# A change to a kernel

A Trainium2 kernel in raw Bass. Each change is traced through the code before it is run; then its result is given, and at the end why.

## The inputs

From the reference program:

~~~python
D_MODEL = 1024
BATCH = 1
SEQ = 512
DEPTH = 2
N_HEADS = 16
N_KV_HEADS = 2
HEAD_DIM = 64
GROUP = N_HEADS // N_KV_HEADS
ROT_DIM = HEAD_DIM // 4
ROPE_THETA = 500000.0
WINDOW = 128
BLOCK = 128
CONV_CH = D_MODEL // 2
CONV_WIDTH = 31
D_FF = -(-(8 * D_MODEL) // (3 * 256)) * 256
EPS = 1e-6
Q_W = N_HEADS * HEAD_DIM
KV_W = N_KV_HEADS * HEAD_DIM
IN_W = Q_W + 2 * KV_W + 2 * CONV_CH + 2 * D_MODEL
SPLITS = tuple(int(s) for s in np.cumsum([Q_W, KV_W, KV_W, CONV_CH, CONV_CH, D_MODEL])[:])
DEPTH_2 = 1
CHUNK = 128
RET_HEADS = 4
RET_DK = 128
RET_DV = 256
RET_QK_W = RET_HEADS * RET_DK
RET_V_W = RET_HEADS * RET_DV
SGU_GROUPS = 4
SGU_W = 1024
SGU_GW = SGU_W // SGU_GROUPS
D_FF_2 = 2816
CONV_W = 3
ROPE_BASE = 10000.0
IN_SPLITS = (RET_QK_W, RET_QK_W, RET_V_W, RET_V_W, SGU_W, SGU_W, D_MODEL, D_MODEL)
IN_W_2 = sum(IN_SPLITS)
_drawn_inputs = setup_inputs
def setup_inputs(seed=0):
    out = dict(first_inputs(seed))
    for name, value in second_inputs(seed + 1).items():
        if name != "x":
            out[name + "_2"] = value
    return out
def setup_inputs(seed=0):
    import zlib
    import numpy as np
    out = dict(_drawn_inputs(seed))
    spreads = {}
    factors = {'norm_mix': 3.009,
     'q_norm': 8.0,
     'k_norm': 8.0,
     'sinks': 18.089,
     'conv_ln_g': 3.41,
     'conv_ln_b': 3.681,
     'sgu_ln_b_2': 20.338,
     'b_spatial_2': 19.359,
     'conv_b_2': 4.06,
     'sgu_ln_g_2': 5.611,
     'g_post_mix_2': 3.79,
     'g_pre_ffn_2': 3.029,
     'g_post_ffn_2': 4.334}
    for name, (base, spread) in spreads.items():
        noise = np.random.default_rng([zlib.crc32(name.encode()), seed]).standard_normal(out[name].shape)
        drawn = base * np.exp(spread * noise) if base else spread * noise
        out[name] = __import__('jax').numpy.asarray(drawn.astype(out[name].dtype))
    for name, factor in factors.items():
        out[name] = (out[name] * factor).astype(out[name].dtype)
    return out
~~~

## The kernel

This version passes the check below. Parts that the changes do not touch are left out, as marked.

~~~python
# ... lines 1 to 4 stand in the diff
ALU = mybir.AluOpType
ACT = mybir.ActivationFunctionType
F32 = mybir.dt.float32
F32R = mybir.dt.float32r
P = 128
D = 1024
T = 512
KT = D // P
TB = T // P
DEPTH = 2
HEADS, KV_HEADS, HD = 16, 2, 64
QT = HEADS * HD // P
CONV_CH, TAPS = 512, 31
CT = CONV_CH // P
PADW = T + 32
FF = 2816
FT = FF // P
EPS = 1e-6
ROT = HD // 4
RH, DK, DV = 4, 128, 256
SGU_G = 4
# ... lines 26 to 32 stand in the diff
assert sum(map(sum, TAPS_U)) + sum(TAPS_KV) + sum(map(sum, TAPS_Q)) + sum(TAPS_B) == CT * TAPS
WARM = 6
TABLES_DURING = {0: (1, 2), 1: (3,)}
# ... lines 36 to 49 stand in the diff
C_N = 384
A_QN, A_KN, A_SINK, A_CW, A_CB, A_LG, A_LB, A_GF, A_GN = 0, 1, 2, 18, 142, 146, 150, 154, 162
A_N = 170
B_G0, B_GP, B_GF, B_GO, B_DL, B_CV = 0, 8, 16, 24, 32, 40
B_N = B_CV + 8 * FT
class Loops:
# ... lines 56 to 60 left out
        if sem.name not in self.counts:
# ... lines 62 to 64 left out
    def loop(self, start, end):
        key = (self.name, self.n_loops)
        self.n_loops += 1
        strides = self.strides.setdefault(key, {})
        with self.eng.Fori(start, end) as i:
            outer = {k: (c.base, c.n) for k, c in self.counts.items()}
            for k, c in self.counts.items():
                if strides.get(k, 0):
                    c.base, c.n = self.eng.snap(c.base + c.n + (i - start) * strides[k]), 0
            before = {k: c.n for k, c in self.counts.items()}
            yield i
            for k, c in self.counts.items():
                strides[k] = c.n - before.get(k, 0)
        for k, c in self.counts.items():
            base, n = outer.get(k, (0, 0))
            c.base, c.n = base, n + (end - start) * strides[k]
class Count:
    def __init__(self, eng, sem):
        self.eng, self.sem, self.base, self.n = eng, sem, 0, 0
    def up(self, by=1):
        self.n += by
        return by
    def skip(self, by=1):
        self.n += by
    def next(self, by=1):
        self.n += by
        return self.base + self.n
    def now(self, back=0):
        return self.base + (self.n - back)
def program(nc, W, X, CONST, PARL, PARS, ROPE1, ROPE2, SGT, DIST, GOUT, OUT, strides):
    with ExitStack() as ctx:
# ... lines 96 to 103 left out
        raw = sb("w_raw", [P, 2, CH])
        whi = sb("w_hi", [P, 2, CH], F32R)
        wlo = sb("w_lo", [P, 2, CH], F32R)
# ... lines 107 to 110 left out
        parl = sb("parl", [P, A_N])
        pars = sb("pars", [P, B_N])
        rstd = sb("rstd", [P, T])
# ... lines 114 to 116 left out
        tA = sb("tA", [P, T + 2])
        tB = sb("tB", [P, T + 2])
        tC = sb("tC", [P, T])
        tD = sb("tD", [P, T])
# ... lines 121 to 132 left out
        xh = sb("in_hi", [P, KT, T], F32R)
        (xf,) = phase(("in_sum", [P, KT, T], F32))
        xl = sb("in_lo", [P, KT, T], F32R)
        _, _, w3 = phase(("act_hi__", [P, FT, T], F32), ("act__", [P, FT - 2, T], F32), ("w_third_sum", [P, 2, CH // 4], F32))
        acth, actl = phase(("act_hi", [P, FT, T], F32R), ("act_lo", [P, FT, T], F32R))
        _, actf = phase(("act_hi_", [P, FT, T], F32R), ("act", [P, FT, T], F32))
        early = [P, 3, KT // 2, T // 2]
        erh, erl = phase(("early_hi", early, F32R), ("early_lo", early, F32R))
        _, erf = phase(("early_hi_", early, F32R), ("early", early, F32))
        (ga, y, apad, qr, _, kd, _, va, _, pr, pt, _, rope1) = phase(
            ("gate_a", [P, KT, T], F32), ("conv_y", [P, CT, T], F32), ("conv_in", [P, CT, PADW], F32),
            ("q", [P, 2, T], F32), ("q_pad", [P, 2, T], F32), ("k", [P, 2, T], F32),
            ("k_pad", [P, 2, T], F32), ("v", [P, TB, 2, 128], F32), ("v_pad", [P, TB, 4, 128], F32),
            ("probs", [P, 2, 4, 256], F32), ("probs_turned", [P, 2, 896], F32), ("probs_pad", [P, 2, 896], F32),
            ("rope1", [P, 2, T], F32))
        _, _, cvh, _, gb2, gb4, gb3, mh, ml, cvl, gb67, gb01, gb5 = phase(
# ... lines 149 to 154 left out
        (us, sv, _, _, gtab, btab, st, _, bsp, wspr) = phase(
            ("u_gelu", [P, KT, T], F32), ("sv", [P, TB, D], F32), ("sv_pad", [P, TB, D], F32),
            ("sv_pad_", [P, TB, D], F32), ("sgu_g", [P, D], F32), ("sgu_b", [P, D], F32),
            ("bn", [P, TB, 2, 6], F32), ("sgu_pad", [P, 2 * D - TB * 2 * 6], F32),
            ("sgu_bias", [P, SGU_G, P], F32), ("w_sp", [P, SGU_G, P], F32))
        _, _, _, yh, yl = phase(
# ... lines 161 to 168 left out
        _, _, dist = phase(("msgu_d", [P, KT, T], F32), ("og_d", [P, KT // 2, T], F32), ("dist", [P, 2, DWIN], F32))
        _, _, ogh, ogl, ar = phase(
# ... lines 171 to 175 left out
        mm = [psum("mm0", [P, T]), psum("mm1", [P, T])]
        sp = [psum("sp0", [P, 4, 256]), psum("sp1", [P, 4, 256])]
        spf = [t[:, :, :].rearrange("p a b -> p (a b)") for t in sp]
# ... lines 179 to 194 left out
        s_whi = sem("w_hi_ready")
        s_w = sem("w_ready")
        s_mm = sem("tile_ready")
        s_half = sem("half_done")
        s_mmf = sem("tile_taken")
# ... lines 200 to 202 left out
        s_val = sem("vector_value")
# ... lines 204 to 207 left out
        s_sq = sem("square_ready")
        s_sum = sem("square_added")
# ... lines 210 to 237 left out
        s_do = sem("vector_own")
# ... lines 239 to 254 left out
        s_so = sem("weight_operand_ready")
        s_ds = sem("weight_sum_by_vector")
# ... lines 257 to 259 left out
        s_sm = sem("strassen_product_ready")
        s_sc = sem("product_copied")
        s_sv = sem("product_taken")
        s_cv = sem("kept_act_ready")
# ... lines 264 to 268 left out
        TH = T // 2
        gout = sq[:, :, :].rearrange("p a t -> p (a t)")
        up_banks = [(mm[0][:], mm[1][:]), (spf[0][:, 0:T], spf[0][:, T:2 * T])]
        four = (*up_banks[0], *up_banks[1])
# ... lines 273 to 277 left out
        two = onr[:, 1, 0:P:HD].bitcast(F32)
        ems, kt, kr, ks = (ga[:, k, :] for k in range(4, KT))
        LEAD = TAPS - 1
        def tile(t, m, lo=0, hi=T):
            if isinstance(m, int):
                return t[:, m, lo:hi]
            return t[:, bass.ds(m, 1), lo:hi].rearrange("p a t -> p (a t)")
        def col(t, c):
            return t[:, c:c + 1] if isinstance(c, int) else t[:, bass.ds(c, 1)]
# ... lines 287 to 289 left out
        OP = CH // 4
        quarters = tuple(slice(i * OP, (i + 1) * OP) for i in range(4))
        parts = tuple(slice(i * OP // 2, (i + 1) * OP // 2) for i in range(2))
        A12, A22, A21, A11 = (slice(i * OP, (i + 1) * OP) for i in range(4))
        T1, T2, B21, B11, T3, T4, B22 = range(7)
        first_half, second_half = slice(0, TH), slice(TH, T)
# ... lines 296 to 301 left out
        def spot(t, n):
            return t[:, n // 4, n % 4 * OP:n % 4 * OP + OP]
# ... lines 304 to 309 left out
        bank_x = [four[0][:, 0:TH], four[1][:, 0:TH]]
        bank_y = [spf[a][:, 0:TH] for a in range(2)]
        bank_z = [spf[a][:, T:T + TH] for a in range(2)]
        banks_yz = [sp[a][:, 0:4:2, :] for a in range(2)]
        copies_12 = [tD[:], sq[:, 0, :]]
# ... lines 315 to 320 stand in the diff
            L = Loops(e, "sp", strides)
            w_free, raw_q, k_in, k_turned = (L.count(s) for s in (s_w, s_qr, s_kr, s_kt))
            operands = L.count(s_so)
            def load_free(n, slot, read, cols=CH):
                e.wait_ge(s_so, read)
                e.dma_start(raw[:, slot, 0:cols],
                            W[bass.ds(n, 1), :, 0:cols].rearrange("a p c -> (a p) c")).then_inc(s_raw[slot], 16)
            def swap_pairs(dst, src):
                for to, at in ((0, 1), (1, 0)):
                    e.dma_start(dst[to:P:PAIR, :], src[at:P:PAIR, :]).then_inc(s_sw, 16)
            def swap_halves(dst, src, told):
                for to, at in ((slice(0, DK // 2), slice(DK // 2, DK)), (slice(DK // 2, DK), slice(0, DK // 2))):
                    e.dma_start(dst[to, :], src[at, :]).then_inc(told, 16)
            def load(n, slot, cols=CH):
                e.wait_ge(s_w, w_free.next())
                e.dma_start(raw[:, slot, 0:cols],
                            W[bass.ds(n, 1), :, 0:cols].rearrange("a p c -> (a p) c")).then_inc(s_raw[slot], 16)
            def stage(n0, pairs, cols=(CH, CH)):
                with L.loop(0, pairs) as i:
                    for c in range(2):
                        load(n0 + i * 2 + c, c, cols[c])
            def first_weights(n, cs, landed):
                e.dma_start(raw[:, n, cs], W[n:n + 1, :, cs].rearrange("a p c -> (a p) c")).then_inc(landed, 16)
            def x_tiles(a, b, landed):
                e.dma_start(x[:, a:b, :], X[a:b].rearrange("k p t -> p k t")).then_inc(landed, 16)
# ... lines 346 to 364 left out
            with L.loop(0, DEPTH) as l:
# ... lines 366 to 394 left out
                def pair_weights(n_pair, slot, free, free_third):
                    e.wait_ge(s_so, free)
                    for cs, told in ((slice(2 * OP, CH), s_front[slot]), (slice(0, 2 * OP), s_raw[slot])):
                        e.dma_start(raw[:, slot, cs],
                                    W[bass.ds(n_pair, 1), :, cs].rearrange("a p c -> (a p) c")).then_inc(told, 16)
                    e.wait_ge(s_so, free_third)
                    e.dma_start(w3[:, slot, :], W[bass.ds(n_pair, 1), :, A21].rearrange("a p c -> (a p) c")).then_inc(s_w3[slot], 16)
                for slot in range(2):
                    e.dma_start(w3[:, slot, :],
                                W[bass.ds(n + (gate_up + slot), 1), :, A21].rearrange("a p c -> (a p) c")).then_inc(s_w3[slot], 16)
                pair_weights(n + (gate_up + 2), 0, operands.now(-5), operands.now(-6))
                pair_weights(n + (gate_up + 3), 1, operands.now(-12), operands.now(-13))
                operands.skip(16)
                with L.loop(0, L_GU // 2 - 2) as i:
# ... lines 409 to 421 stand in the diff
            sg = SGT[:, 2 * D:].rearrange("p (a g q) -> p a g q", a=2, g=SGU_G)
            for t, src in ((gtab, SGT[:, 0:D]), (btab, SGT[:, D:2 * D]), (bsp, sg[:, 0]), (wspr, sg[:, 1])):
                e.dma_start(t[:], src).then_inc(s_tab, 16)
            load(n + 2, 0)
            w_free.skip(1)
            load(n + 3, 1)
            stage(n + 4, (S_SV + S_U + S_SGU) // 2 - 2)
# ... lines 429 to 456 left out
        def _(e):
            L = Loops(e, "pool", strides)
            sq_in, added, zeroed = L.count(s_sq), L.count(s_sum), L.count(s_zs)
# ... lines 460 to 523 left out
        def _(e):
            L = Loops(e, "act", strides)
            whi_out, tiles, half, taken = L.count(s_whi), L.count(s_mm), L.count(s_half), L.count(s_mmf)
# ... lines 527 to 529 left out
            sqq, sq_out, added = L.count(s_sqq), L.count(s_sq), L.count(s_sum)
            scores, mxs, ex, turned, copied, gate = (L.count(s) for s in (s_s, s_m, s_e, s_pt, s_pc, s_ga))
            root, gel, par, r2 = L.count(s_rs), L.count(s_gel), L.count(s_par), L.count(s_r2)
            high, sums = L.count(s_sh), L.count(s_ds)
            done, copies = L.count(s_sm), L.count(s_sc)
# ... lines 535 to 542 left out
            def prep(slot, cols=CH, after_half=False):
                e.wait_ge(s_raw[slot], raws[slot].next(16))
                if after_half:
                    e.wait_ge(s_half, half.next())
                else:
                    e.wait_ge(s_mm, tiles.now())
                e.activation(whi[:, slot, 0:cols], raw[:, slot, 0:cols], ACT.Copy).then_inc(s_whi, whi_out.up())
# ... lines 550 to 553 left out
            def prep_part(slot, cs):
                e.activation(whi[:, slot, cs], raw[:, slot, cs], ACT.Copy).then_inc(s_whi, whi_out.up())
            def inverse_root(src, dst, signal=None):
                e.activation(src, src, ACT.Ln).then_inc(s_ao, own.up())
                e.wait_ge(s_ao, own.now())
                told = signal or fn
                e.activation(dst, src, ACT.Exp, scale=-0.5).then_inc(told.sem, told.up())
            def hi(dst, src, scale=1.0):
                e.activation(dst, src, ACT.Copy, scale=scale).then_inc(s_fn, fn.up())
            def square(src, k):
                e.activation(tile(sq, k), src, ACT.Square).then_inc(s_sq, sq_out.up())
# ... lines 565 to 656 left out
            for l in range(0, DEPTH):
# ... lines 658 to 760 left out
                def high_of(n, src):
                    e.activation(spot(whi, n), src, ACT.Copy).then_inc(s_sh, high.up())
# ... lines 763 to 765 left out
                def landed(slot):
                    e.wait_ge(s_raw[slot], raws[slot].next(16))
# ... lines 768 to 784 left out
                def squared(m, d):
                    e.wait_ge(s_sum, added.next())
                    square(x[:, m, :], d)
# ... lines 788 to 874 left out
                def silu():
                    e.wait_ge(s_val, val.next())
                    e.activation(tC[:], tA[:, 0:T], ACT.Silu).then_inc(s_fn, fn.up())
                def gated_pair(p, m, split):
                    last = p == FT - 1
                    e.wait_ge(s_ds, sums.next())
                    e.wait_ge(s_sm, done.now(1))
                    high_of(5, raw[:, p % 2, A12])
                    copied_out(copy_1[p % 2], bank_x[p % 2], 0)
                    if not last:
                        e.wait_ge(s_sm, done.now())
# ... lines 886 to 891 left out
                    if not last:
                        e.wait_ge(s_sm, done.now(-3))
                        first_and_second_high(p + 1)
                        e.wait_ge(s_sm, done.now(-4))
                        landed((p + 1) % 2)
                        other_highs(p + 1)
                        done.skip(7)
                    if split:
# ... lines 900 to 938 stand in the diff
            for i in range(2):
                prep(0, after_half=True)
                if i == 0:
                    e.wait_ge(s_msf, misc_taken.next())
                    inverse_root(tD[:], rstd[:], signal=root)
# ... lines 944 to 1151 left out
        def _(e):
# ... lines 1153 to 1184 left out
            def prep(slot, cols=CH, first=0):
                e.wait_ge(s_whi, whi_in.next())
                TT(wlo[:, slot, first:cols], raw[:, slot, first:cols], r32(whi[:, slot, first:cols]),
                   ALU.subtract).then_inc(s_w, w_out.up())
# ... lines 1189 to 1202 left out
            def lo(dst, src, hi_, out=None):
                e.wait_ge(s_fn, fn.next())
                told = out or sub
                TT(dst, src, r32(hi_), ALU.subtract).then_inc(told.sem, told.up())
            def in_lo(m, g):
                e.wait_ge(s_fn, fn.next())
                STT(tile(xl, m), tile(x, m), g, r32(tile(xh, m)), ALU.mult, ALU.subtract).then_inc(s_in, in_out.up())
            def last_square():
                e.wait_ge(s_sq, squares.next(KT))
                e.wait_ge(s_sum, added.next(KT - 1))
                TT(ssum[:], ssum[:], sq[:, (KT - 1) % 2, :], ALU.add).then_inc(s_sum, added.up())
            def prep_and_sum():
                e.wait_ge(s_whi, whi_in.next())
                for cs in (slice(0, CH // 2), slice(CH // 2, CH)):
                    TT(wlo[:, 1, cs], raw[:, 1, cs], r32(whi[:, 1, cs]), ALU.subtract).then_inc(s_w, w_out.up())
                    if cs.start == 0:
                        lo(ssr[:], ssum[:], sumh[:], rot)
# ... lines 1220 to 1277 left out
            for l in range(0, DEPTH):
# ... lines 1279 to 1485 left out
                def low_of(n, src):
                    e.wait_ge(s_sh, highs.next())
                    TT(spot(wlo, n), src, r32(spot(whi, n)), ALU.subtract).then_inc(s_so, operands.up())
# ... lines 1489 to 1650 left out
                for p in range(2, FT - 1):
                    gated_pair(p, p - 1, p > KEPT)
                gate_takes(FT - 2, 1)
                low_of(5, raw[:, 1, A12])
                silu = fn.next()
                low_of(4, w3[:, 1, :])
# ... lines 1657 to 1698 stand in the diff
                e.wait_ge(s_gel, gel.next())
                e.bn_stats(st[:, b, i, :], sv[:, b, i * T:i * T + T]).then_inc(s_do, own.up())
            for i in range(2):
                prep(0)
                if i == 0:
# ... lines 1704 to 1706 left out
                for b in range(TB):
                    e.wait_ge(s_mm, tiles.next())
                    TS(sv[:, b, i * T:i * T + T], four[wide_banks[b]], rt[:, b:b + 1], None, ALU.mult).then_inc(s_mmf, taken.up())
# ... lines 1710 to 1720 left out
            for c in range(S_U):
                step(TS(sv[:, c, :], sv[:, c, :], mv[:, c, 0:1], mv[:, c, 1:2], ALU.subtract, ALU.mult))
                step(TT(sv[:, c, :], sv[:, c, :], gtab[:], ALU.mult))
                TT(sv[:, c, :], sv[:, c, :], btab[:], ALU.add).then_inc(s_sub, sub.up())
# ... lines 1725 to 1912 left out
            first, second = halves
# ... lines 1914 to 1991 left out
            for b, pair in enumerate(rows):
                for d, bank in enumerate(pair):
# ... lines 1994 to 1997 left out
                    TT(zr[:, b, cs], bank, gout[:, cs], ALU.mult).then_inc(s_do, own.up())
# ... lines 1999 to 2005 left out
        def _(e):
            L = Loops(e, "pe", strides)
            w_in, tiles, half, taken = L.count(s_w), L.count(s_mm), L.count(s_half), L.count(s_mmf)
            misc, misc_taken, inp, sub, rot = (L.count(s) for s in (s_ms, s_msf, s_in, s_sub, s_rot))
# ... lines 2010 to 2012 left out
            sums, k_turned, k_doubled = (L.count(s) for s in (s_hs, s_kt, s_kd))
            combos, operands, done = L.count(s_cmb), L.count(s_so), L.count(s_sm)
            copies, products, kept = L.count(s_sc), L.count(s_sv), L.count(s_cv)
# ... lines 2016 to 2020 left out
            def mm3(out, ah, al, bh, bl, first, last, **kw):
                if out.shape[-1] == 256:
                    out, bh, bl = (t[:, ::-1] for t in (out, bh, bl))
                MM(out, ah, bh, start=first, stop=False, **kw)
                MM(out, ah, bl, start=False, stop=False, **kw)
                return MM(out, al, bh, start=False, stop=last, **kw)
# ... lines 2027 to 2034 stand in the diff
                return ins
            def out_tile(bank, slot, at, hi_, lo_, n_k, ready=None):
                e.wait_ge(s_mmf, taken.next())
                product(bank, slot, at, hi_, lo_, range(n_k), ready).then_inc(s_mm, tiles.up())
            def small(lhs, rhs, src=None):
                if src is not None:
# ... lines 2041 to 2048 left out
            def tile_with_sum(bank, slot, at, n, low, j=0):
# ... lines 2050 to 2052 left out
                product(bank, slot, at + n, xh, xl, range(n, KT), first=False).then_inc(s_mm, tiles.up())
# ... lines 2054 to 2057 left out
            def first_pair():
                e.wait_ge(s_mmf, taken.next())
                for k in range(KT):
                    if k % HK == 0:
                        e.wait_ge(s_w, w_in.next())
# ... lines 2063 to 2069 left out
                e.wait_ge(s_w, w_in.next())
# ... lines 2071 to 2074 left out
                product(1, 1, KT - 1, xh, xl, range(KT - 1, KT), first=False).then_inc(s_mm, tiles.up())
                e.wait_ge(s_w, w_in.next())
                product(3, 1, KT, xh, xl, range(KT)).then_inc(s_mm, tiles.up())
# ... lines 2078 to 2080 left out
            def pair(hi_, lo_, ready=None, norm=False):
                for c in range(2):
                    e.wait_ge(s_w, w_in.next())
                    for d in range(2):
                        if norm and c == 0 and d == 1:
# ... lines 2086 to 2106 stand in the diff
                        e.wait_ge(s_cmb, combos.now(-ready(k)))
                    a = slice(k * P, k * P + P)
                    ins = mm3(out, spot(whi, n)[:, a], spot(wlo, n)[:, a], token_operand(HIGH, o, k),
                              token_operand(LOW, o, k), start and k == 0, k == HK - 1, skip_group_check=True)
                ins.then_inc(s_sm, done.up())
            def operand(n):
                e.wait_ge(s_so, operands.now(-n))
            def first_gated_pair():
# ... lines 2115 to 2120 left out
                e.wait_ge(s_sc, copies.now(-1))
# ... lines 2122 to 2125 left out
                e.wait_ge(s_sc, copies.now(-2))
                operand(6)
                times(bank_x[0], 4, T3, False, later(5))
                e.wait_ge(s_sc, copies.now(-3))
# ... lines 2130 to 2161 left out
            def gated_pair(p):
                a = p % 2
                last = p == FT - 1
# ... lines 2165 to 2299 left out
            def token_major(slot, bank, b, ready=None, free=taken):
                e.wait_ge(free.sem, free.next())
                ts = slice(b * P, (b + 1) * P)
                for k in range(KT):
                    if ready is not None:
                        e.wait_ge(ready.sem, ready.next())
# ... lines 2306 to 2309 left out
            def wide(slot, b, ready=None, parts=False):
                ts = slice(b * P, (b + 1) * P)
                for j in range(KT // 2):
                    k = slot * (KT // 2) + j
                    if parts and j % 2 == 0:
                        e.wait_ge(s_w, w_in.next())
                    if ready is not None:
                        e.wait_ge(ready.sem, ready.next())
                    ws = slice(T * j, T * j + T)
                    ins = mm3(four[wide_banks[b]], xh[:, k, ts], xl[:, k, ts], whi[:, slot, ws], wlo[:, slot, ws],
                              k == 0, k == KT - 1)
# ... lines 2321 to 2327 stand in the diff
            sum_halves(0, ssr[:])
            e.wait_ge(s_w, w_in.next(2))
            for b in range(TB):
                wide(1, b, None if b else inp).then_inc(s_mm, tiles.up())
                if b == 1:
                    e.wait_ge(s_rs, 1)
                    by_tokens(rstd)
            e.wait_ge(s_w, w_in.next())
# ... lines 2336 to 2338 left out
            ins.then_inc(s_half, half.up())
            e.wait_ge(s_w, w_in.next())
# ... lines 2341 to 2345 left out
            e.wait_ge(s_sub, sub.next(S_U))
# ... lines 2347 to 2421 left out
            first, second = halves
# ... lines 2423 to 2480 left out
            def turn_x(b):
# ... lines 2482 to 2486 left out
                for m in range(KT):
                    bank = (left, right)[m // TB]
# ... lines 2489 to 2505 left out
            last = S_DOWN - 1
# ... lines 2507 to 2534 left out
def rope_tables(theta, rot, width):
    half = rot // 2
# ... lines 2537 to 2555 left out
def kernel(**inputs):
# ... lines 2557 to 2559 left out
    W = np.zeros((N_CHUNKS, P, CH), np.float32)
    at = [0]
    def tiles_chunk(*tiles):
        c = 0
        for m, c0 in tiles:
            kt = m.shape[0] // P
            W[at[0], :, c:c + kt * P] = m[:, c0:c0 + P].reshape(kt, P, P).transpose(1, 0, 2).reshape(P, kt * P)
            c += kt * P
        at[0] += 1
    def columns_chunk(m, c0):
        W[at[0]] = m[:, c0:c0 + 256].reshape(KT, P, 256).transpose(1, 0, 2).reshape(P, CH)
        at[0] += 1
    def wide_chunks(m, c0):
        for r in (m[:D // 2], m[D // 2:]):
            W[at[0]] = r[:, c0:c0 + T].reshape(KT // 2, P, T).transpose(1, 0, 2).reshape(P, CH)
            at[0] += 1
    def all_tiles(m, order=range(KT)):
        for c in range(0, KT, 2):
            tiles_chunk((m, order[c] * P), (m, order[c + 1] * P))
    def up_chunks(m, parts=(0, 1, 2, 3)):
        for t in range(FT):
# ... lines 2581 to 2590 stand in the diff
    q_w, kv_w = HEADS * HD, KV_HEADS * HD
    u0 = q_w + 2 * kv_w
    ga0 = u0 + 2 * CONV_CH
    for l in range(DEPTH):
        w = np.array(a["w_in"][l])
        qk = w[:, :q_w + kv_w].reshape(D, HEADS + KV_HEADS, HD)
# ... lines 2597 to 2640 left out
        W[at[0]] = a["w_down_2"][2 * c * P:2 * (c + 1) * P].reshape(2, P, D).transpose(1, 0, 2).reshape(P, CH)
# ... lines 2642 to 2661 left out
    for _ in range(2):
# ... lines 2663 to 2669 left out
~~~

## The check

Each version is built for the chip and then run in the instruction-level simulator with its race detector on. The run must end, and the outputs must be finite and agree with the reference within bounds. A version can fail by a data race, a semaphore race, a deadlock, NaN or inf, wrong values, a read of memory that it has not written, or a refusal by the build. The simulator fills memory that was never written with NaN and refuses most reads of bytes that still belong to an earlier tile.

## Change 1, to the kernel above

~~~diff
--- before.py
+++ after.py
@@ -1,4 +1,5 @@
 from contextlib import ExitStack, contextmanager
+import itertools
 import concourse.bass as bass
 from concourse import mybir
 import numpy as np
@@ -26,7 +27,6 @@
 DWIN = T + (TB - 1) * P
 CH = 2048
 PAIR = HD // (ROT // 2)
-HALF = FT // 2 * P
 TAPS_U, TAPS_KV = ((2, 3), (3, 3, 1), (3, 2, 3)), (1, 1, 1)
 TAPS_Q = ((2, 0, 3, 1, 2),) + (QT - 1) * ((2, 2, 2, 1, 3),)
 TAPS_B = (2, 1, 7, 5, 6, 2)
@@ -36,14 +36,22 @@
 LN_EXP = "natural_log_exp_and_others"
 SIGMOID = "sigmoid_and_others"
 SILU = "silu_and_others"
-L_UG, L_KV, L_QG, L_GB, L_CO, L_OUT, L_GU, L_DOWN = 4, 2, 8, 4, 2, 4, 22, 16
+L_UG, L_KV, L_QG, L_GB, L_CO, L_OUT, L_GU, L_DOWN = 4, 2, 8, 4, 2, 4, 22, 12
 L_CHUNKS = L_UG + L_KV + L_QG + L_GB + L_CO + L_OUT + L_GU + L_DOWN
 S_SV, S_U, S_SGU, S_RET, S_AR, S_RO, S_OUT, S_UP, S_DOWN = 4, 4, 8, 12, 4, 4, 4, 22, 11
 L_MM = 58
 KEPT = 12
 OUT_ORDER = (0, 4, 1, 5, 2, 6, 3, 7)
 GATE_UP = L_UG + L_KV + L_QG + L_GB + L_CO + L_OUT
-DOWN_ORDER = tuple(range(KEPT, FT)) + tuple(range(KEPT))
+BLOCK = 4
+PLAIN = tuple(range(KEPT, FT)) + tuple(range(2 * BLOCK, KEPT))
+DOWN_STEPS = ((False, 0), (False, 1), (True, 0), (True, 1), (False, 2), (True, 2), (False, 3), (True, 3))
+RING, N_SPOTS = 8, 7
+DOWN_CHUNKS = tuple(n for blocks, _ in DOWN_STEPS for n in ((7,) if blocks else (4, 3)))
+DOWN_ENDS = tuple(itertools.accumulate(DOWN_CHUNKS))
+D_SPOTS = DOWN_ENDS[-1]
+BLOCK_AT = (0, 3, 3, 3, 1, 2, 0)
+UP_FREES = (0, 1, 3, 4, 5, 6, 2, 7)
 S_CHUNKS = S_SV + S_U + S_SGU + S_RET + S_AR + S_RO + S_OUT + S_UP + S_DOWN
 N_CHUNKS = DEPTH * L_CHUNKS + S_CHUNKS
 C_ID, C_MASK = 0, 128
@@ -315,6 +323,22 @@
         copy_1, copy_2 = ([t[:, h] for t in copies_12] for h in (first_half, second_half))
         copy_5 = [tB[:, TH:T], sq[:, 1, 0:TH]]
         minus_g = sm[:, 0, :]
+        TD4, TD1, TD2, TD3 = range(4)
+        sum_11, sum_w = spf[1][:, 0:TH], spf[1][:, T:T + TH]
+        def down_bank(p):
+            return (four[0], four[1]) if p % 2 == 0 else (four[3], four[2])
+        def down_sum(t, o):
+            return t[:, 2 * o:2 * o + 2, :].rearrange("p a (b c) -> p (a b) c", b=2)
+        def down_spot(n):
+            blocks, p = DOWN_STEPS[n // N_SPOTS]
+            return blocks, p, n % N_SPOTS
+        def down_raw(n):
+            blocks, _, j = down_spot(n)
+            c = next(i for i, end in enumerate(DOWN_ENDS) if n < end)
+            q = BLOCK_AT[j] if blocks else n - (DOWN_ENDS[c] - DOWN_CHUNKS[c])
+            return c, raw[:, c % 2, quarters[q]]
+        def spot_freed(n):
+            return UP_FREES[n] if n < RING else n
         block = ctx.enter_context(nc.Block())
         @block.sync
         def _(e):
@@ -409,13 +433,14 @@
                     for c in range(2):
                         pair_weights(n + (gate_up + 4) + i * 2 + c, c, operands.now(-1), operands.now(-3))
                         operands.skip(5)
-                load_free(n + (L_CHUNKS - L_DOWN), 0, operands.now(-1), HALF)
+                load_free(n + (L_CHUNKS - L_DOWN), 0, operands.now(-1))
                 operands.skip(5)
-                load_free(n + (L_CHUNKS - L_DOWN + 1), 1, operands.now(-1), HALF)
+                load_free(n + (L_CHUNKS - L_DOWN + 1), 1, operands.now(-1), DOWN_CHUNKS[1] * OP)
                 operands.skip(2)
-                stage(n + (L_CHUNKS - L_DOWN + 2), L_DOWN // 2 - 1, (HALF, HALF))
-                load(n + L_CHUNKS, 0)
-                load(n + (L_CHUNKS + 1), 1)
+                for c in range(2, L_DOWN + 2):
+                    cols = DOWN_CHUNKS[c] * OP if c < L_DOWN and DOWN_CHUNKS[c] == 3 else CH
+                    load_free(n + (L_CHUNKS - L_DOWN + c), c % 2, operands.now(-DOWN_ENDS[c - 2]), cols)
+                operands.skip(D_SPOTS)
             n = DEPTH * L_CHUNKS
             w_free.skip(1)
             e.wait_ge(s_mmf, DEPTH * L_MM + 2)
@@ -900,39 +925,94 @@
                         act_high(m)
                 for p in range(2, FT):
                     gated_pair(p, p - 1, p > KEPT)
-                def prep_down(slot, product):
-                    landed(slot)
-                    e.wait_ge(s_sm, done.now(-product))
-                    e.activation(whi[:, slot, 0:HALF], raw[:, slot, 0:HALF], ACT.Copy).then_inc(s_whi, whi_out.up())
+                up_done = done.now()
+                def spot_done(n):
+                    e.wait_ge(s_sm, up_done + 7 + n + 1)
+                def spot_high(n):
+                    blocks, _, j = down_spot(n)
+                    c, src = down_raw(n)
+                    if n == DOWN_ENDS[c] - DOWN_CHUNKS[c]:
+                        landed(c % 2)
+                    if blocks and j in (2, 3, 5, 6):
+                        e.wait_ge(s_ds, sums.now(-{2: 1, 3: 3, 5: 2, 6: 4}[j]))
+                        if j == 6:
+                            sums.skip(4)
+                    e.wait_ge(s_sm, up_done + spot_freed(n))
+                    high_of(n % RING, src)
                 def kept_high(m):
                     hi(acth[:, m, :], actf[:, m, :])
-                prep_down(0, 3)
-                e.wait_ge(s_sm, done.now(-4))
-                kept_high(0)
-                kept_high(1)
+                def block_copy(i, dst):
+                    spot_done(i)
+                    e.activation(dst, sum_11, ACT.Copy).then_inc(s_sc, copies.up())
+                def down_sum_high(o):
+                    e.wait_ge(s_val, val.next())
+                    hi(down_sum(xh, o), down_sum(xf, o))
+                def next_high(m):
+                    hi(xh[:, m, :], x[:, m, :], parl[:, m + A_GN:m + A_GN + 1])
+                def x_squares(p, final=False):
+                    e.wait_ge(s_val, val.next(2))
+                    if final:
+                        next_high(2 * p)
+                        next_high(2 * p + 1)
+                    for d, m in enumerate((2 * p + 1, 2 * p)):
+                        squared(m, d)
+                for n in range(3):
+                    spot_high(n)
+                e.wait_ge(s_sm, up_done + 4)
+                kept_high(2 * BLOCK)
+                kept_high(2 * BLOCK + 1)
                 silu()
-                kept_high(2)
+                kept_high(2 * BLOCK + 2)
                 act_high(FT - 1)
-                prep_down(1, 7)
-                done.skip(7)
-                for m in range(3, KEPT):
-                    kept_high(m)
-                def down(m, d, cols=HALF):
-                    prep(0, min(cols, CH // 2) if cols == CH else cols, after_half=True)
-                    if cols == CH:
-                        prep_part(0, slice(CH // 2, CH))
-                    tiles.skip(1)
-                    prep(1, cols)
-                    e.wait_ge(s_sum, added.next())
-                    taken.skip(1)
-                    e.wait_ge(s_val, val.next())
-                    hi(tile(xh, m), tile(x, m), col(parl, m + A_GN))
-                    square(tile(x, m), d)
-                for i in range(0, KT // 2 - 1):
-                    down(i * 2, 0)
-                    down(i * 2 + 1, 1)
-                down(KT - 2, 0)
-                down(KT - 1, 1, CH)
+                spot_high(3)
+                kept_high(2 * BLOCK + 3)
+                for n in range(4, RING):
+                    spot_high(n)
+                done.skip(7 + D_SPOTS)
+                for i in range(D_SPOTS):
+                    blocks, p, j = down_spot(i)
+                    final = p == KT // 2 - 1
+                    if i == 0:
+                        hi(acth[:, 0:BLOCK, first_half], actf[:, 0:BLOCK, first_half])
+                    if i == 1:
+                        hi(acth[:, BLOCK:2 * BLOCK, :], actf[:, BLOCK:2 * BLOCK, :])
+                    if i == 2:
+                        down_sum_high(TD1)
+                        down_sum_high(TD2)
+                    if i == 3:
+                        down_sum_high(TD3)
+                        down_sum_high(TD4)
+                    if blocks and j == 0:
+                        if p:
+                            e.wait_ge(s_mmf, taken.now(-2 * p))
+                        block_copy(i, tD[:, first_half])
+                    if blocks and j == 3:
+                        block_copy(i, tD[:, second_half])
+                    if blocks and j == 5:
+                        block_copy(i, tC[:, first_half])
+                    if i + RING < D_SPOTS:
+                        spot_high(i + RING)
+                    if i > 0 and down_spot(i - 1)[0] and j == 1 and DOWN_STEPS[i // N_SPOTS - 1][0]:
+                        x_squares(DOWN_STEPS[i // N_SPOTS - 1][1])
+                    if blocks and final:
+                        if j == 0:
+                            landed(0)
+                            prep_part(0, slice(0, CH // 2))
+                        if j == 1:
+                            spot_done(i)
+                            next_high(0)
+                            next_high(1)
+                        if j == 2:
+                            spot_done(i)
+                            prep_part(0, slice(CH // 2, CH))
+                        if j == 3:
+                            for m in (2, 3, 4, 5):
+                                next_high(m)
+                landed(1)
+                spot_done(D_SPOTS - 1)
+                prep_part(1, slice(0, CH))
+                x_squares(KT // 2 - 1, True)
+                taken.skip(KT)
                 sum_hi()
             e.preload_act_table_set(LN_EXP)
             e.wait_ge(s_tab, 64)
@@ -1657,42 +1737,103 @@
                 act_of(FT - 2, FT - 2, 2, val, silu)
                 act_low(FT - 2)
                 up_takes(FT - 1, 5, 2)
-                prep(0, HALF)
+                up_done = done.now()
+                def spot_low(n):
+                    blocks, _, j = down_spot(n)
+                    c, src = down_raw(n)
+                    low_of(n % RING, src)
+                    a11, a12, a21, a22 = (raw[:, c % 2, q] for q in quarters)
+                    if blocks and j == 1:
+                        e.wait_ge(s_so, operands.now())
+                        TT(a22, a21, a22, ALU.add).then_inc(s_ds, wsums.up())
+                        e.wait_ge(s_ds, wsums.now())
+                        TT(a21, a11, a21, ALU.subtract).then_inc(s_ds, wsums.up())
+                    if blocks and j == 2:
+                        e.wait_ge(s_so, operands.now())
+                        TT(a22, a22, a11, ALU.subtract).then_inc(s_ds, wsums.up())
+                        e.wait_ge(s_ds, wsums.now())
+                        TT(a11, a12, a22, ALU.subtract).then_inc(s_ds, wsums.up())
+                spot_low(0)
+                spot_low(1)
                 def kept_low(m):
                     lo(actl[:, m, :], actf[:, m, :], acth[:, m, :], kept)
-                kept_low(0)
+                kept_low(2 * BLOCK)
                 gate_takes(FT - 1, 6)
-                kept_low(1)
+                kept_low(2 * BLOCK + 1)
                 last_silu = fn.next()
-                kept_low(2)
+                spot_low(2)
+                kept_low(2 * BLOCK + 2)
                 act_of(FT - 1, FT - 1, 7, val, last_silu)
-                done.skip(7)
+                done.skip(7 + D_SPOTS)
                 act_low(FT - 1)
-                prep(1, HALF)
-                for m in range(3, KEPT):
-                    kept_low(m)
-                def down(m, d, cols=HALF):
-                    if cols == CH:
-                        prep(0, CH // 2)
-                        prep(0, CH, CH // 2)
-                    else:
-                        prep(0, cols)
-                    e.wait_ge(s_mm, tiles.next())
-                    scaled = (tA, tB)[d][:, 0:T]
-                    TT(scaled, mm[d][:], rstd[:], ALU.mult).then_inc(s_mmf, taken.up())
+                kept_low(2 * BLOCK + 3)
+                for n in range(3, RING):
+                    spot_low(n)
+                b11, b12 = actf[:, 0:BLOCK, first_half], actf[:, 0:BLOCK, second_half]
+                b21, b22 = actf[:, BLOCK:2 * BLOCK, first_half], actf[:, BLOCK:2 * BLOCK, second_half]
+                def down_sum_low(o):
+                    lo(down_sum(xl, o), down_sum(xf, o), down_sum(xh, o), kept)
+                def second_row_takes(p):
+                    e.wait_ge(s_sc, copies.now(-3))
+                    TT(tC[:, second_half], sum_w, tC[:, first_half], ALU.add).then_inc(s_do, own.up())
+                    e.wait_ge(s_val, val.now())
+                    e.wait_ge(s_do, own.now())
+                    TT(tB[:, 0:T], down_bank(p)[1], tC[:], ALU.add).then_inc(s_mmf, taken.up())
+                def first_row_takes(p, i):
+                    e.wait_ge(s_sm, up_done + 7 + i + 1)
+                    TT(tA[:, 0:T], down_bank(p)[0], tD[:], ALU.add).then_inc(s_mmf, taken.up())
                     e.wait_ge(s_mmf, taken.now())
-                    TT(tile(x, m), tile(x, m), scaled, ALU.subtract).then_inc(s_val, val.up())
-                    in_lo(m, col(parl, m + A_GN))
-                    if cols == CH:
-                        last_square()
-                        prep_and_sum()
-                    else:
-                        prep(1, cols)
-                for i in range(0, KT // 2 - 1):
-                    down(i * 2, 0)
-                    down(i * 2 + 1, 1)
-                down(KT - 2, 0)
-                down(KT - 1, 1, CH)
+                    for t in (tB, tA):
+                        TT(t[:, 0:T], t[:, 0:T], rstd[:], ALU.mult).then_inc(s_do, own.up())
+                    for m, t, back in ((2 * p + 1, tB, 1), (2 * p, tA, 0)):
+                        e.wait_ge(s_do, own.now(back))
+                        TT(x[:, m, :], x[:, m, :], t[:, 0:T], ALU.subtract).then_inc(s_val, val.up())
+                    copies.skip(3)
+                for i in range(D_SPOTS):
+                    blocks, p, j = down_spot(i)
+                    final = p == KT // 2 - 1
+                    if i == 0:
+                        TT(down_sum(xf, TD1), b12, b11, ALU.subtract).then_inc(s_val, val.up())
+                        e.wait_ge(s_val, val.now())
+                        TT(down_sum(xf, TD2), b22, down_sum(xf, TD1), ALU.subtract).then_inc(s_val, val.up())
+                    if i == 1:
+                        TT(down_sum(xf, TD3), b22, b12, ALU.subtract).then_inc(s_val, val.up())
+                        e.wait_ge(s_val, val.now(1))
+                        TT(down_sum(xf, TD4), b21, down_sum(xf, TD2), ALU.subtract).then_inc(s_val, val.up())
+                    if i == 2:
+                        e.wait_ge(s_val, val.now())
+                        lo(actl[:, 0:BLOCK, first_half], b11, acth[:, 0:BLOCK, first_half], kept)
+                        lo(actl[:, BLOCK:2 * BLOCK, :], actf[:, BLOCK:2 * BLOCK, :], acth[:, BLOCK:2 * BLOCK, :], kept)
+                    if i == 3:
+                        down_sum_low(TD1)
+                        down_sum_low(TD2)
+                    if i == 4:
+                        down_sum_low(TD3)
+                        down_sum_low(TD4)
+                    if blocks and j == 3:
+                        e.wait_ge(s_sc, copies.now(-2))
+                        TT(tD[:, second_half], sum_w, tD[:, second_half], ALU.add).then_inc(s_do, own.up())
+                    if blocks and j == 5:
+                        second_row_takes(p)
+                    if blocks and j == 6:
+                        first_row_takes(p, i)
+                    if i + RING < D_SPOTS:
+                        spot_low(i + RING)
+                    if blocks and final:
+                        if j == 0:
+                            prep(0, CH // 2)
+                        if j == 1:
+                            in_lo(0, col(parl, A_GN))
+                            in_lo(1, col(parl, A_GN + 1))
+                        if j == 2:
+                            prep(0, CH, CH // 2)
+                        if j == 3:
+                            for m in (2, 3, 4, 5):
+                                in_lo(m, col(parl, m + A_GN))
+                in_lo(KT - 2, col(parl, KT - 2 + A_GN))
+                in_lo(KT - 1, col(parl, KT - 1 + A_GN))
+                last_square()
+                prep_and_sum()
             mean_square(D, tD[:])
             e.memset(ssum[:], 0.0).then_inc(s_do, own.up())
             def piece(b, i):
@@ -2027,8 +2168,7 @@
             def product(bank, slot, at, hi_, lo_, ks, ready=None, first=True, last=True):
                 for j, k in enumerate(ks):
                     if ready is not None:
-                        told = ready[k >= KEPT] if isinstance(ready, tuple) else ready
-                        e.wait_ge(told.sem, told.next())
+                        e.wait_ge(ready.sem, ready.next())
                     a = slice((at + j) * P, (at + j + 1) * P)
                     ins = mm3(four[bank], whi[:, slot, a], wlo[:, slot, a], hi_[:, k, :], lo_[:, k, :],
                               first and j == 0, last and j == len(ks) - 1)
@@ -2086,21 +2226,63 @@
                             tile_with_sum(1, 0, KT, 2, ssr[:])
                         else:
                             out_tile(d, c, KT * d, hi_, lo_, KT, ready if c == d == 0 else None)
+            def plain_part(p, n):
+                bank = down_bank(p)
+                if p > 1:
+                    e.wait_ge(s_mmf, taken.now(-2 * p))
+                for t in range(BLOCK * N_SPOTS):
+                    d, j = t // len(PLAIN), t % len(PLAIN)
+                    k, a = PLAIN[j], slice(t % BLOCK * P, t % BLOCK * P + P)
+                    if t % BLOCK == 0:
+                        operand(n + 1)
+                    if p == 0 and j == 0:
+                        e.wait_ge(s_sv, products.now(0 if d else 3))
+                    if p == 0 and d == 0:
+                        told = kept if k < KEPT else sub
+                        e.wait_ge(told.sem, told.next())
+                    ins = mm3(bank[d], spot(whi, n % RING)[:, a], spot(wlo, n % RING)[:, a],
+                              acth[:, k, :], actl[:, k, :], j == 0, j == len(PLAIN) - 1)
+                    if t % BLOCK == BLOCK - 1:
+                        ins.then_inc(s_sm, done.up())
+                        n += 1
+            def block_times(out, n, hi_, lo_, start):
+                operand(n + 1)
+                for k in range(BLOCK):
+                    a = slice(k * P, k * P + P)
+                    ins = mm3(out, spot(whi, n % RING)[:, a], spot(wlo, n % RING)[:, a], hi_[:, k, :], lo_[:, k, :],
+                              start and k == 0, k == BLOCK - 1, skip_group_check=True)
+                ins.then_inc(s_sm, done.up())
+            def acts(k, half):
+                return acth[:, k:k + BLOCK, half], actl[:, k:k + BLOCK, half]
+            def sums_of(o):
+                return down_sum(xh, o), down_sum(xl, o)
+            def block_part(p, n):
+                first, second = down_bank(p)
+                if p == 0:
+                    e.wait_ge(s_cv, kept.now(-1))
+                e.wait_ge(s_sc, copies.now())
+                block_times(sum_11, n, *acts(0, first_half), True)
+                if p == 0:
+                    e.wait_ge(s_cv, kept.next(6))
+                block_times(second[:, first_half], n + 1, *sums_of(TD4), False)
+                if p:
+                    e.wait_ge(s_mmf, taken.now(-(2 * p + 1)))
+                block_times(sum_w, n + 2, *sums_of(TD1), True)
+                e.wait_ge(s_sc, copies.now(-1))
+                block_times(sum_11, n + 3, *sums_of(TD2), False)
+                block_times(first[:, first_half], n + 4, *acts(BLOCK, first_half), False)
+                e.wait_ge(s_sc, copies.now(-2))
+                block_times(sum_11, n + 5, *sums_of(TD3), False)
+                block_times(first[:, second_half], n + 6, *acts(BLOCK, second_half), False)
+                copies.skip(3)
             def down():
-                def two(ready):
-                    for d in range(2):
-                        e.wait_ge(s_w, w_in.next())
-                        e.wait_ge(s_mmf, taken.next())
-                        if ready is not None:
-                            e.wait_ge(s_sv, products.now(0 if d else 3))
-                        ins = product(d, 0, 0, acth, actl, DOWN_ORDER[:FT // 2], None if d else ready, last=False)
-                        ins.then_inc(s_half, half.up())
-                        e.wait_ge(s_w, w_in.next())
-                        ins = product(d, 1, 0, acth, actl, DOWN_ORDER[FT // 2:], None if d else ready, first=False)
-                        ins.then_inc(s_mm, tiles.up())
-                two((kept, sub))
-                with L.loop(1, KT // 2):
-                    two(None)
+                for i, (blocks, p) in enumerate(DOWN_STEPS):
+                    if blocks:
+                        block_part(p, i * N_SPOTS)
+                    else:
+                        plain_part(p, i * N_SPOTS)
+                operands.skip(D_SPOTS)
+                taken.skip(KT)
             def times(out, n, o, start, ready=None):
                 for k in range(HK):
                     if ready is not None:
@@ -2321,7 +2503,7 @@
                 return ins
             e.wait_ge(s_mmf, taken.next())
             for b in range(TB):
-                if b == TB - 1:
+                if b == TB - 2:
                     e.wait_ge(s_mmf, taken.next())
                 ins = wide(0, b, None if b else inp, parts=b == 0)
             ins.then_inc(s_half, half.up())
@@ -2581,10 +2763,18 @@
             tiles_chunk((m, t * P), (m, FF + t * P))
             W[at[0] - 1] = W[at[0] - 1].reshape(P, 4, CH // 4)[:, list(parts)].reshape(P, CH)
     def down_chunks(m):
-        m = m.reshape(FT, P, D)[list(DOWN_ORDER)].reshape(FF, D)
-        for c in range(KT):
-            for h in range(2):
-                tiles_chunk((m[h * HALF:(h + 1) * HALF], c * P))
+        m = m.reshape(FT, P, KT, P)
+        for blocks, p in DOWN_STEPS:
+            if blocks:
+                tiles = [(k, 2 * p + i) for i in range(2) for k in range(2 * BLOCK)]
+                parts = (tiles,)
+            else:
+                tiles = [(k, 2 * p + i) for i in range(2) for k in PLAIN]
+                parts = (tiles[:4 * BLOCK], tiles[4 * BLOCK:])
+            for part in parts:
+                for i, (k, t) in enumerate(part):
+                    W[at[0], :, i * P:(i + 1) * P] = m[k, :, t, :]
+                at[0] += 1
     parl = np.zeros((DEPTH, P, A_N), np.float32)
     pars = np.zeros((P, B_N), np.float32)
     by_tile = lambda v: v.reshape(-1, P).T
~~~

### Trace

1. Hunks in order.
- Import `itertools`; `HALF` goes.
- `L_DOWN` 16→12; `BLOCK`=4, `PLAIN`=(12..21, 8..11), 14 tiles; `DOWN_CHUNKS`=(4,3,4,3,7,7,4,3,7,4,3,7), `DOWN_ENDS`=(4,7,11,14,21,28,32,35,42,46,49,56), `D_SPOTS`=56.
- Helpers: `sum_11`, `sum_w` in `spf[1]`, `down_bank`, `down_sum`, `down_raw`, `spot_freed`.
- SP: `raw` loads wait on `s_so`.
- ACT: ring of 8 `whi` spots, copies to `tD`, `tC`, sum highs in `xh`.
- DVE: `wlo` spots, weight sums in `raw`, token sums in `xf`, takes through `tA`, `tB`.
- PE: `product` simplified; `plain_part`, `block_part`; the second `s_mmf` wait before `wide` moves to b=2.
- Host: `down_chunks` relaid.

2. Constants. `DOWN_CHUNKS` has 12 entries, equal to `L_DOWN`. The host writes 4×1+4×2=12 chunks, with 16 tiles (2048 columns) or 12 tiles (1536=3×`OP`). These agree.

3. Algebra. Spot sources by `BLOCK_AT`: A11, A22, S1=A21+A22, S2=S1−A11, A12, S3=A11−A21, S4=A12−S2. Token operands: B11, T4=B21−T2, T1=B12−B11, T2=B22−T1, B21, T3=B22−B12, B22.
- `sum_11` runs P1, then U2=P1+S2T2, then U3=U2+S3T3. `sum_w`=S1T1=P5.
- `tD`=(P1, U2+P5); `first` adds A12B21 and S4B22, giving C11 and C12.
- `second` first half adds A22T4, so C21=U3+A22T4. `tC`=(U3, U3+P5) gives C22.
This is Winograd's form, and the values agree.

4. PSUM bits. The Trainium skill, "PSUM — Partial Sum Buffer", states that a first matmul clears the written-bits of its whole bank on the quadrants it writes. `sum_11` is columns 0:256 of `spf[1]` (first bank) and `sum_w` is columns 512:768 (second bank), so each `start=True` clears only its own bank. `four` is `mm[0]`, `mm[1]` and the two banks of `spf[0]`. The plain part writes all 512 columns, so the `start=False` block products accumulate.

5. `raw` reloads. Chunk c waits `s_so` ≥ base+`DOWN_ENDS[c-2]`, the low of the last spot of chunk c−2, which follows its high through `s_sh`. In a block chunk the weight sums precede the j=6 low on DVE, and ACT's j=6 high waits for `s_ds`+4. Deadlock check: chunk 2 needs low 3, before the loop; chunk 3 needs low 6, also before the loop, while `landed` comes at spot 11 (i=3). Chunk 12 needs 49 (low 48, i=40); ACT's `landed(0)` is at i=49. No cycle forms.

6. In-place sums. `a22 += a21` follows `wait_ge(s_so, operands.now())` after low 1, so both reads of A22 are done. The high for j=2 waits +1, j=3 waits +3, j=5 +2, j=6 +4. `a22 -= a11` follows low 2; `a11` is overwritten after `s_ds` reaches +3, and its readers (high 0, low 0, sum 2, sum 3) are covered by those waits. Closed.

7. Ring reuse. With `done.skip(7 + D_SPOTS)`, product n ends at up_done+8+n. High n≥8 waits up_done+n, which is product n−8, the slot's last reader. `prep_part(0, 0:1024)` at i=49 overwrites ring spots 0,1 (products 48, 49) after `block_copy(49)` waits product 49. The second half at j=2 waits product 51 (spots 2,3). Slot 1 waits product 55.

8. `s_val`/`s_fn` counts. DVE raises `s_val` for TD1, TD2, TD3, TD4, and ACT takes them in that order. ACT's `fn` order is B11 high, B2x high, four sum highs; DVE's `lo` calls consume them in the same order. On `s_cv`, PE takes 4 kept tiles at p=0, waits +1 for B11, then `next(6)`. The `sub` waits run for k=12..21; the old order's tuple indexing cannot be reconciled further, since the producing lines are left out.

9. `s_mmf` on PE. Each pair raises it twice: second row 2p+1, first row 2p+2. Plain 2 waits +4? `taken.now(-2*p)` is base+2p, so +4 for p=2. Step order is plain0, plain1, block0, block1, plain2. Banks `mm[0]`, `mm[1]` need only +2, but +4 arrives after block 1, which precedes plain 2 on PE. DVE reaches i=27 after lows up to spot 34, whose highs need products ≤26. It is satisfiable. Plain 3 waits +6, block 2's takes, which precede it.

10. `block_part(p)` for p≥1: `wait_ge(s_mmf, taken.now(-(2 * p + 1)))` before the `sum_w` product. The DVE reader to be cleared is `second_row_takes(p-1)`, which raises the count to 2(p−1)+1=2p−1. The code waits base+2p+1. For p=1 that is +3, raised by `second_row_takes(1)` at i=26. The PE base is common with `plain_part`: `taken.skip(KT)` comes only at the end of `down`, and the old loop's first `taken.next()` needs comparing. The old PE waited `next()` before tile 0 with a DVE increment only after tile 0, so PE's counter lags: at entry, PE's count+1 is already met by an earlier increment. The `wide` wait `taken.next()` before any take shows the same lag of at least one. `out_tile` alternates two banks with `next()` each, so tile t waits for the take of tile t−2: the lag L is 2 with two credits. This corrects step 9: PE's base+2p equals DVE takes 2p−2. Plain 2 waits take 2 and plain 3 waits take 4, exactly the previous users of those banks. Block p waits take 2p−1, exactly `second_row_takes(p-1)`. No deadlock.

11. ACT's `wait_ge(s_mmf, taken.now(-2 * p))` before overwriting `tD` needs DVE take 2p (`first_row_takes(p-1)` reads `tD`). That holds if ACT's counter has no lag; the author uses a different expression from the one in PE's `block_part`, and ACT's earlier counting is left out. `tC` first half is rewritten at j=5, after that same wait.

12. After the last layer, PE's first `next()` is take 7 and the second, take 8, now precedes b=2. Pair 3 uses `four[3]` (take 8) and `four[2]` (take 7). `wide_banks` is left out, and so is most of `first_pair`, whose printed products on banks 3 come late.

13. `xh` reuse. `next_high(0..5)`: TD4 lives in tiles 0,1, read by product 50, waited at j=1. TD1 and TD2 (tiles 2–5) are read by products 51 and 52; `block_copy(52)` precedes at j=3. TD3 (tiles 6,7) is read by product 54, covered by `spot_done(55)`. `x` tiles 0–5 were waited through `x_squares` at i=22, 29, 50; at i=50 that precedes the j=1 branch.

14. DVE neighbours. `tB` is rewritten after `wait_ge(s_val, val.now())`, which also clears `tA`. `TT(tC second half)` overwrites what the previous take read, ordered by `wait_ge(s_mmf, taken.now())`. `tD`'s second half is rewritten in place after `s_sc`+2. Each TT has at most one PSUM input. Bank `sum_11`: PE waits `s_sc` +0, +1, +2 before each product. `squared` waits on `s_sum`, with 8 squares as before.

15. Weighing. Counts, algebra and banks close once the two-credit lag is applied. The riskiest accesses are the `sum_w` restart, closed by `taken.now(-(2 * p + 1))`, and ACT's `tD` copy, closed by `taken.now(-2 * p)`. No printed line shows a fault, so a pass is forecast.

Verdict before the run: it passes the check (chance of passing: 66 in 100).

### Result

The version failed with a data race.

~~~text
RaceCondition: Single-core race (core 0)
WRITE(x) without proper synchronization with prior op READ(x) which is Activation instruction #640, but this WRITE is only synchronized with Activation instructions through #636.
Prior Instruction I-2444 : ACT Activation wait:S[square_added]>=19 out=[dt.float32@sq_set:[[1024, 128], [1, 512]]] in=[dt.float32@x_set+3584:[[4096, 128], [1, 512]], 0, 1, 0] func=ActivationFunctionType.Square  update:S[square_ready]++1
Current Instruction I-6301 : DVE TensorTensor wait:S[vector_own]>=269 out=[dt.float32@x_set+3584:[[4096, 128], [1, 512]]] in=[dt.float32@x_set+3584:[[4096, 128], [1, 512]], dt.float32@tB_set:[[514, 128], [1, 512]]] op=AluOpType.subtract  update:S[vector_value]++1
~~~

## Trying a fix

The message has DVE writing `x` at +3584, tile 7, from `tB` in `first_row_takes(3, 55)`, while ACT's `Square` #640 has already read it; that write is ordered only after ACT #636. ACT calls `x_squares` at j == 1 when `DOWN_STEPS[i // N_SPOTS - 1][0]` and also `down_spot(i - 1)[0]`. For j == 1 the latter is the current step's flag. Two block steps in a row occur only at i=22, so pairs 1 and 2 are never squared. `x_squares(3, True)` then waits for 8 of this phase's `s_val` increments instead of 12, and its first square waits `square_added` 19 as the third, not seventh. The repair must run `x_squares` after each of blocks 0, 1, 2. The added condition kept i=1 from wrapping to `DOWN_STEPS[-1]`; `i > N_SPOTS` does that.

~~~diff
--- before.py
+++ after.py
@@ -993,5 +993,5 @@
                     if i + RING < D_SPOTS:
                         spot_high(i + RING)
-                    if i > 0 and down_spot(i - 1)[0] and j == 1 and DOWN_STEPS[i // N_SPOTS - 1][0]:
+                    if i > N_SPOTS and j == 1 and DOWN_STEPS[i // N_SPOTS - 1][0]:
                         x_squares(DOWN_STEPS[i // N_SPOTS - 1][1])
                     if blocks and final:
~~~

The calls fall at i=22, 29 and 43, after DVE's takes at 20, 27 and 41, so ACT consumes 12 `s_val` increments and makes eight squares, the count that `last_square` expects. DVE reaches those takes with lows up to spot 48, whose highs ACT issues earlier, so no cycle forms. The bank and ring reuse before the reported write already ran. The layer's end, where `prep_and_sum` and the next banks follow, remains untested. Chance of passing: 76 in 100.

The patched version passed the check.

The run confirms that the guard was the fault: with it replaced, the race is gone, and the layer's end, which the forecast left open, also passes, in the simulator and not on a chip. The patch cures the fault. It restores calls that were missing and gives up no part of the change. `x_squares` is called under a guard at this one place; the last call is unguarded, so no second place needs mending.

## Why change 1 failed

The rule comes from the code: ACT may read an updated `x` tile only after waiting for the `s_val` count of DVE's write to it, or for something that is itself ordered after that write. Before the change, each of the eight `down` calls on ACT waited `val.next()` ahead of its high and its square, one wait for each of DVE's eight `x` writes, so the counts could not drift apart.

A chip would be harmed: the Trainium skill, "Trainium Architecture — The Big Picture", states that engines synchronize only through semaphores, so ACT can read tiles 6 and 7 before their update. With 4 squares in the down steps of a layer, `squares.next(KT)` in `last_square` would likely hang as well (not run).

The trace in hindsight. Step 13 went wrong: "`x` tiles 0–5 were waited through `x_squares` at i=22, 29, 50". The guard was never evaluated; the calls were assumed from its intent. At i=29 `down_spot(i - 1)[0]` is False, and at i=50 the previous step `(False, 3)` is plain. Index 50 is wrong even for the patched version, whose third call is at i=43.

Step 14's "8 squares as before" is false: two calls of `x_squares` give 4. Step 8 balanced `s_val` only for the four token sums and left out the two increments in each `first_row_takes`. Setting those 8 against ACT's two `val.next(2)` would have shown the shortfall of 4 and the early release of the final call. Step 15's "Counts, algebra and banks close" rested on these steps, and its "No printed line shows a fault" is false: the guard is printed in the diff.

To carry over. When a rewritten loop puts a counted semaphore wait behind a compound guard on the loop index, evaluate the guard at every candidate index and list the calls that fire. Then total the producer's increments against the consumer's waits for that semaphore over the whole loop.
